# A change to a kernel

A Trainium2 kernel in Tile. Each change is traced through the code before it is run; then its result is given, and at the end why.

## The inputs

From the reference program:

~~~python
D_MODEL = 1024
BATCH = 1
SEQ = 512
DEPTH = 2
D_MIX = D_MODEL
SB_HEAD_DIM = 64
SB_HEADS = (D_MIX // 2) // SB_HEAD_DIM
SB_WIDTH = SB_HEADS * SB_HEAD_DIM
SB_BLOCK = 128
GLA_HEADS = 4
GLA_DV = (D_MIX // 2) // GLA_HEADS
GLA_DK = GLA_DV // 2
GLA_K_WIDTH = GLA_HEADS * GLA_DK
GLA_V_WIDTH = GLA_HEADS * GLA_DV
GLA_RANK = 16
GLA_GATE_NORM = 16.0
GLA_CHUNK = 64
D_IN_PROJ = 3 * SB_WIDTH + 2 * GLA_K_WIDTH + 2 * GLA_V_WIDTH + GLA_RANK
N_GROUPS = 4
EXPERTS_PER_GROUP = 8
TOP_K_IN_GROUP = 2
D_EXPERT = 256
N_MOD = 6
EPS = 1e-6
kernel_name = "hybrid_sb_gla_hmoe_adaln"
_drawn_inputs = setup_inputs
def setup_inputs(seed: int = 0) -> dict:
    key = jax.random.key(seed)
    ks = jax.random.split(key, 20)
    f32 = jnp.float32
    nrm = lambda k, shape, s: jax.random.normal(k, shape, f32) * s
    L, D = DEPTH, D_MODEL
    return {
        "x": nrm(ks[0], (BATCH, SEQ, D), 1.0),
        "c": nrm(ks[1], (BATCH, D), 1.0),
        "w_ada": nrm(ks[2], (L, D, N_MOD * D), 0.5 * D ** -0.5),
        "b_ada": nrm(ks[3], (L, N_MOD * D), 0.02),
        "norm_mix": 1.0 + nrm(ks[4], (L, D), 0.02),
        "norm_ffn": 1.0 + nrm(ks[5], (L, D), 0.02),
        "w_in": nrm(ks[6], (L, D, D_IN_PROJ), D ** -0.5),
        "w_gk2": nrm(ks[7], (L, GLA_RANK, GLA_K_WIDTH), GLA_RANK ** -0.5),
        "b_gk": 2.0 + nrm(ks[8], (L, GLA_K_WIDTH), 0.1),
        "q_gain": 1.0 + nrm(ks[9], (L, SB_HEAD_DIM), 0.02),
        "k_gain": 1.0 + nrm(ks[10], (L, SB_HEAD_DIM), 0.02),
        "gla_gain": 1.0 + nrm(ks[11], (L, GLA_DV), 0.02),
        "w_out": nrm(ks[12], (L, D_MIX, D), D_MIX ** -0.5),
        "w_router_grp": nrm(ks[13], (L, D, N_GROUPS), D ** -0.5),
        "b_router_grp": nrm(ks[14], (L, N_GROUPS), 0.01),
        "w_router_exp": nrm(ks[15], (L, D, N_GROUPS * EXPERTS_PER_GROUP), D ** -0.5),
        "b_router_exp": nrm(ks[16], (L, N_GROUPS * EXPERTS_PER_GROUP), 0.01),
        "w_gate": nrm(ks[17], (L, N_GROUPS, EXPERTS_PER_GROUP, D, D_EXPERT), D ** -0.5),
        "w_up": nrm(ks[18], (L, N_GROUPS, EXPERTS_PER_GROUP, D, D_EXPERT), D ** -0.5),
        "w_down": nrm(ks[19], (L, N_GROUPS, EXPERTS_PER_GROUP, D_EXPERT, D), D_EXPERT ** -0.5),
    }
def setup_inputs(seed=0):
    import zlib
    import numpy as np
    out = dict(_drawn_inputs(seed))
    spreads = {}
    factors = {'norm_mix': 4.057,
     'norm_ffn': 3.149,
     'b_gk': 3.142,
     'q_gain': 8.0,
     'k_gain': 7.466,
     'gla_gain': 7.547,
     'b_router_grp': 5.635,
     'b_router_exp': 4.292}
    for name, (base, spread) in spreads.items():
        noise = np.random.default_rng([zlib.crc32(name.encode()), seed]).standard_normal(out[name].shape)
        drawn = base * np.exp(spread * noise) if base else spread * noise
        out[name] = __import__('jax').numpy.asarray(drawn.astype(out[name].dtype))
    for name, factor in factors.items():
        out[name] = (out[name] * factor).astype(out[name].dtype)
    return out
~~~

## The kernel

This version passes the check below. Parts that the changes do not touch are left out, as marked.

~~~python
import math
from contextlib import ExitStack
import concourse.bass as bass
import concourse.tile as tile
from concourse import mybir
from concourse.bass import ds
from concourse._compat import with_exitstack
F = mybir.dt.float32
R = mybir.dt.float32r
BF = mybir.dt.bfloat16
I32 = mybir.dt.int32
U32 = mybir.dt.uint32
AF = mybir.ActivationFunctionType
OP = mybir.AluOpType
AX = mybir.AxisListType
PSUM = bass.MemoryType.PSUM
D, S, L = 1024, 512, 2
P = 128
NT, KT = S // P, D // P
EPS = 1e-6
SBW, GKW, GVW, RANK, NIN = 512, 256, 512, 16, 3088
NE, FE, CAP = 32, 256, 64
NX = 16
@with_exitstack
def hybrid_decoder_kernel(ctx, tc, x, c, w_ada, b_ada, norm_mix, norm_ffn, w_in, w_gk2, b_gk, q_gain,
# ... lines 26 to 28 left out
    const = ctx.enter_context(tc.tile_pool(name="const", bufs=1))
    tiny = ctx.enter_context(tc.tile_pool(name="tiny", bufs=2))
    dram = ctx.enter_context(tc.tile_pool(name="dram", bufs=1, space=bass.MemoryType.DRAM))
    V, A, G, T, SY = nc.vector, nc.scalar, nc.gpsimd, nc.tensor, nc.sync
    def slots(pool, tag, bufs, size):
        def get(shape, dt=F, name=None):
            n = 2 if dt == BF else 4
            for d in shape[1:]:
                n *= d
            assert n <= size, (tag, shape)
            return pool.tile(shape, dt, name=name or tag, tag=tag, bufs=bufs)
        return get
    xq = slots(const, "xq", 2, 8192)
    gts = slots(const, "gate_f", 1, 4096)
    small = slots(const, "junk", 1, 1024)
    rowt = slots(const, "row", 2, 2048)
    psum = [None]
    def psum_pool(name):
        if psum[0]:
            psum[0].__exit__(None, None, None)
        psum[:] = [tc.tile_pool(name=name, bufs=1, space=PSUM, reuse_waits="tile")]
        psum.append(psum[0].__enter__())
    def bank(name, tag, bufs, shape=None):
        return psum[1].tile(shape or [P, 512], F, name=name, tag=tag, bufs=bufs)
    def acc(name="acc"):
        return bank(name, "acc", 4)
    def att(name="att"):
        return bank(name, "att", 3)
    def misc(name="misc", shape=None):
        return bank(name, "misc", 1, shape)
    def mm(o, a, b, start, stop):
        T.matmul(o, a, b, start=start, stop=stop, skip_group_check=True)
    def pm(o, a, b, start, stop):
        tc.keep_in_program_order(T.matmul(o, a, b, start=start, stop=stop, skip_group_check=True))
    def keep_warm(b, n):
        ps = bank("warm", "y", 2)
        for _ in range(n):
            pm(ps[:, 0:b.shape[-1]], ident, b, True, True)
    def kept_dma(eng, o, a):
        tc.keep_in_program_order(eng.dma_start(o, a))
    def along(src, offset, n):
        return bass.AP(tensor=src.tensor, offset=src.offset + offset, ap=[[0, P], [1, n]])
    def split(src, hi, lo, eng=V):
        A.activation(hi, src, AF.Copy)
        eng.tensor_tensor(lo, src, hi.bitcast(F), op=OP.subtract)
    def rsqrt(o, a, eps, eng=A):
        V.tensor_scalar(a, a, eps, None, op0=OP.add)
        t = tiny.tile(list(o.shape), F, name="newton")
        if eng is A:
            A.activation(t, a, AF.Ln)
            A.activation(o, t, AF.Exp, scale=-0.5)
        else:
            tc.keep_in_program_order(eng.tensor_tensor(o, a, neg_half[:, 0:o.shape[1]], op=OP.pow))
        V.tensor_tensor(t, o, o, op=OP.mult)
        V.scalar_tensor_tensor(t, t, -0.5, a, op0=OP.mult, op1=OP.mult)
        V.scalar_tensor_tensor(o, t, 1.5, o, op0=OP.add, op1=OP.mult)
    def load_x(src, eng):
        xt = []
        v = src.rearrange("(t p) d -> p t d", p=P)
        for i in range(2):
            t = xq([P, 2, D], name="x")
            eng.dma_start(t, v[:, 2 * i:2 * i + 2])
            xt.append(t)
        return xt
    def dump(name, ap):
        if dbg is not None and name in dbg:
            SY.dma_start(dbg[name], ap)
# ... lines 96 to 100 left out
    ident = const.tile([P, P], F, name="ident")
    V.tensor_scalar(ident, jp, 0.0, None, op0=OP.is_equal)
    nU = const.tile([P, P], R, name="nU")
    V.tensor_scalar(nU, jp, 0.0, -1.0, op0=OP.is_le, op1=OP.mult)
    n1 = const.tile([P, P], R, name="n1")
    V.tensor_scalar(n1, jp, 0.0, -1.0, op0=OP.mult, op1=OP.add)
    after = const.tile([P, P], F, name="after")
    V.tensor_scalar(after, jp, 0.0, None, op0=OP.is_gt)
    negm = const.tile([P, P], F, name="negm")
    V.tensor_scalar(negm, jp, 0.0, -30000.0, op0=OP.is_le, op1=OP.mult)
    ones = const.tile([P, P], F, name="ones")
    V.memset(ones, 1.0)
    neg_half = const.tile([P, NT], F, name="neg_half")
    V.memset(neg_half, -0.5)
    after_b = const.tile([P, P], BF, name="after_b")
    V.tensor_copy(after_b, after)
    ones_b = const.tile([P, P], BF, name="ones_b")
    V.memset(ones_b, 1.0)
    glam = const.tile([P, P], F, name="glam")
# ... lines 120 to 127 left out
    iota = const.tile([P, 256], F, name="iota")
    V.tensor_copy(iota, io_i)
    iota16, iota144 = const.tile([P, 8], F, name="iota16"), const.tile([P, NE], F, name="iota144")
# ... lines 131 to 134 left out
    tok = const.tile([P, NT], F, name="tok")
    V.tensor_copy(tok, tok_i)
    sid_i = ints[:, 384:400]
    G.iota(sid_i, pattern=[[P, NE // 2]], base=0, channel_multiplier=1)
    sid = const.tile([P, NE // 2], F, name="sid")
    V.tensor_scalar(sid, sid_i, -1.0, None, op0=OP.mult)
    thr_i = ints[:, 400:407]
    G.iota(thr_i, pattern=[[CAP, 7]], base=CAP, channel_multiplier=0)
    thr = const.tile([P, 7], F, name="thr")
    V.tensor_copy(thr, thr_i)
    reset = const.tile([P, 8, 64], BF, name="reset")
    V.memset(reset, 1.0)
    V.memset(reset[:, :, 0:1], 0.0)
    cT = const.tile([P, KT], F, name="cT")
    SY.dma_start(cT, c.rearrange("o (p k) -> p (o k)", k=KT))
    rows = rowt([100, P], name="rows")
    def load_rows():
        for l in range(L):
            for i in range(2):
                r = 32 * l + 16 * i
                kept_dma(SY, rows[r:r + 16], b_ada[l, 3 * D * i:3 * D * i + 2 * D].rearrange("(r p) -> r p", p=P))
        kept_dma(SY, rows[64:80], norm_mix.rearrange("l (k p) -> (l k) p", p=P))
        kept_dma(SY, rows[80:96], norm_ffn.rearrange("l (k p) -> (l k) p", p=P))
        kept_dma(SY, rows[96:100], b_gk.rearrange("l (g p) -> (l g) p", p=P))
        ps = misc("cols")
        T.transpose(ps[:, 0:100], rows, ident[0:100, 0:100])
        V.tensor_copy(cols, ps[:, 0:100])
    def log_exp():
        tc.keep_in_program_order(A.preload_act_table_set("natural_log_exp_and_others"))
    log_exp()
    cs = ints[:, 640:896].bitcast(F).rearrange("p (k m) -> p k m", k=KT)
    ct1 = const.tile([P, KT], F, name="ct1")
    A.activation(ct1, cT, AF.Exp, scale=-1.0)
    A.activation(ct1, ct1, AF.Ln, bias=1.0)
    A.activation(ct1, ct1, AF.Exp, scale=-1.0)
    tc.keep_in_program_order(V.tensor_tensor(ct1, ct1, cT, op=OP.mult))
    V.tensor_copy(cs, ct1[:, :, None].to_broadcast([P, KT, 32]))
    xs = dram.tile([S, D], F, name="xs")
    xg = dram.tile([S, D], F, name="xg")
    mod = [const.tile([P, 6, KT], F, name=f"mod{l}") for l in range(L)]
    gates, gms = {}, {}
    cols = const.tile([P, 100], F, name="cols")
    bias_r = cols[:, 0:64].rearrange("p (l i k) -> p l i k", l=L, i=4)
    norm_r = cols[:, 64:96].rearrange("p (i l k) -> p i l k", i=2, l=L)
    bgk = cols[:, 96:100]
    halves = {}
    def ada(l, c0, n, raw, bank, tails=None):
        vec, half = c0 // D, c0 % D // 512
        src = w_ada[l].rearrange("(p k) n -> p k n", k=KT)
        ws, m = {}, 1024 // n
        for k in range(0, KT, m):
            w = raw([P, m, n], name="wada")
            (kept_dma if tails is None else lambda e, *a: e.dma_start(*a))(SY, w, src[:, k:k + m, c0:c0 + n])
            for i in range(m):
                ws[k + i] = w[:, i]
        yield
        row = rowt([P, n], name="row")
        if tails is None:
            ps = bank("ada")
            for k in range(KT):
                mm(ps[32 * (k % 4):32 * (k % 4) + 32, 0:n], cs[:, k, :], ws[k], k < 4, k >= 4)
            A.copy(row, ps[:, 0:n])
            yield
            ps = bank("adaT")
            for i in range(n // P):
                mm(ps[:, i:i + 1], row[:, P * i:P * i + P], sel[:, 0:1], i == 0, True)
            modulation(l, vec, slice(c0 % D // P, (c0 % D + n) // P), ps)
            yield
            return
        if vec in (2, 5) and not half:
            gates[l, vec] = (gts if vec == 5 else gms[l])([P, D])
            kept_dma(G, gates[l, vec], along(b_ada, l * 6 * D + vec * D, D))
        V.tensor_scalar(row, ws[0], ct1[:, 0:1], None, op0=OP.mult)
        for k in range(1, KT):
            if k % 3 == 0:
                yield
            V.scalar_tensor_tensor(row, ws[k], ct1[:, k:k + 1], row, op0=OP.mult, op1=OP.add)
        yield
        if vec in (2, 5):
            ps = bank("adaT")
            mm(ps, ones, row, True, True)
            g = gates[l, vec][:, 512 * half:512 * half + 512]
            V.tensor_tensor(g, ps, g, op=OP.add)
            yield
        elif half:
            tails.append(tail(l, vec, [halves.pop((l, vec)), row], bank))
        else:
            halves[l, vec] = row
    def modulation(l, vec, k, ps):
        ffn, scale = vec // 3, vec % 3
        m = mod[l][:, 2 * ffn + 1 - scale, k]
        V.tensor_tensor(m, ps[:, 0:k.stop - k.start], bias_r[:, l, 2 * ffn + scale, k], op=OP.add)
        if scale:
            V.scalar_tensor_tensor(m, m, 1.0, norm_r[:, ffn, l, k], op0=OP.add, op1=OP.mult)
            V.tensor_scalar(m, m, math.sqrt(D), None, op0=OP.mult)
    def tail(l, vec, rows, bank):
        ps = bank("sums")
        for h in range(2):
            mm(ps[64 * h:64 * h + 64], ones[:, 0:64], rows[h], True, True)
        A.copy(rows[1], ps)
        v = dram.tile([2, 512], F, name=f"sums{l}{vec}")
        G.dma_start(v, rows[1][0::64])
        yield
        kp = const.tile([KT, P], F, name="kp", tag="kp")
        G.dma_start(kp, v.rearrange("h (k p) -> (h k) p", p=P))
        yield
        yield
        ps = bank("modT")
        T.transpose(ps[:, 0:KT], kp, ident[0:KT, 0:KT])
        modulation(l, vec, slice(0, KT), ps)
        yield
    def square(ss, xt, tt, q):
        junk = small([P, 512], BF, name="junk")
        A.activation(junk, xt[tt // 2][:, tt % 2, 512 * q:512 * q + 512], AF.Square, accum_out=ss[:, q, tt:tt + 1])
    def inv_rms(ss, eng=A):
        rs = tiny.tile([P, NT], F, name="rs")
        sm = tiny.tile([P, NT], F, name="sm")
        V.tensor_tensor(sm, ss[:, 0], ss[:, 1], op=OP.add)
        rsqrt(rs, sm, D * EPS, eng)
        return rs
    def mixer(l, xt, ss, x_src, pool, later):
        kq = slots(pool, "kq", 5, 2048)
        shl = slots(pool, "shl", 7, 2048)
        two_ = slots(pool, "two", 2, 2048)
        ws_ = slots(pool, "ws", 6, 2048)
        hts = slots(pool, "hT", 3, 8192)
        gl = slots(pool, "gl", 6, 2048)
        val = slots(pool, "val", 5, 4096)
        whl = slots(pool, "whl", 6, 2048)
        raw = slots(pool, "raw", 4, 4096)
        s2 = slots(pool, "s2", 4, 2048)
        mixs = slots(pool, "mix", 6, 4096)
        htx = slots(pool, "hX", 1, 8192)
        gms[l] = slots(pool, "gate_m", 1, 4096)
        for get, n in ((kq, 512), (shl, 512), (two_, 512), (ws_, 512), (hts, 2048), (gl, 512), (val, 1024), (whl, 512),
                       (raw, 1024), (s2, 512), (mixs, 1024), (htx, 2048)):
            G.memset(get([P, n], name="place")[:, 0:1], 0.0)
        first = {}
        if l == 0:
            for k in range(0, KT, 2):
                first[k] = [ada(l, vec * D + P * k, 256, mixs, misc) for vec in (1, 0)]
            xt = [xq([P, 2, D], name="x") for _ in range(2)]
            for tt in range(NT):
                kept_dma(SY, xt[tt // 2][:, tt % 2], x_src[P * tt:P * tt + P, :])
            load_rows()
            for g in first[0]:
                next(g)
        wv = w_in[l].rearrange("(k p) n -> p k n", p=P)
        wo = w_out[l].rearrange("(k p) n -> p k n", p=P)
        gain = const.tile([P, 2], F, name="gain", tag="gain")
        for i, g in enumerate((q_gain, k_gain)):
            for h in range(2):
                G.dma_start(gain[64 * h:64 * h + 64, i:i + 1], g[l].rearrange("(d o) -> d o", o=1))
        V.tensor_scalar(gain[:, 1:2], gain[:, 1:2], 8.0, None, op0=OP.mult)
        glag = const.tile([P, P], F, name="glag", tag="glag")
        G.dma_start(glag, along(gla_gain, l * P, P))
        wg2 = const.tile([RANK, GKW], F, name="wg2", tag="wg2")
        G.dma_start(wg2, w_gk2[l])
        lrT = const.tile([RANK, S], F, name="lrT", tag="lrT")
# ... lines 294 to 297 left out
        pin = tiny.tile([P, 1], F, name="pin")
        A.copy(pin, ss[:, 0, 0:1])
        tc.keep_in_program_order(A.preload_act_table_set("natural_log_exp_and_others"))
        rs = inv_rms(ss, G if l else A)
        xn = []
        for tt in range(NT):
            t = xt[tt // 2][:, tt % 2]
            xn.append(t if l == 0 else mixs([P, D], name="xn"))
            V.tensor_scalar(xn[tt], t, rs[:, tt:tt + 1], None, op0=OP.mult)
        if l:
            for i in range(2):
                kept_dma(G, xs[256 * i:256 * i + 256].rearrange("(t p) d -> p t d", p=P), xt[i])
        hh = [htx([P, 4, S], R, name="hh"), hts([P, 4, S], R, name="hh")]
        hl = [hts([P, 4, S], R, name="hl") for _ in range(2)]
        def transposed(k):
            for g in first.get(k, ()):
                for _ in g:
                    pass
            ps = att("hT")
            for tt in range(NT):
                T.transpose(ps[:, P * tt:P * tt + P], xn[tt][:, P * k:P * k + P], ident)
            hf = s2([P, S], name="hf")
            V.tensor_scalar(hf, ps, mod[l][:, 0, k:k + 1], mod[l][:, 1, k:k + 1], op0=OP.mult, op1=OP.add)
            split(hf, hh[k // 4][:, k % 4], hl[k // 4][:, k % 4])
        mixt = {}
        def mixed(i):
            if i // 2 not in mixt:
                if i // 2 == 3:
                    t = htx([P, 2, 2, S], R, name="mixhl")
                    mixt[3] = (t[:, 0], t[:, 1])
                else:
                    mixt[i // 2] = (mixs([P, 2, S], R, name="mixh"), mixs([P, 2, S], R, name="mixl"))
            h, lo = mixt[i // 2]
            return h[:, i % 2], lo[:, i % 2]
# ... lines 332 to 334 left out
        def advance():
            c = chains.pop(0)
            if next(c, "end") != "end":
                chains.append(c)
        def project(cols, n, nb, finish, feature=False, lead=False):
            held, parts, banks = {}, {}, []
            def load(k):
                if k % 2 == 0:
                    if lead and k:
                        for g in first.get(k, ()):
                            next(g)
                    t = raw([P, 2, n], name="raw")
                    at = 0
                    for start, w in cols:
                        SY.dma_start(t[:, :, at:at + w], wv[:, k:k + 2, start:start + w])
                        at += w
                    held[k], held[k + 1] = t[:, 0], t[:, 1]
            def prep(k):
                if lead:
                    transposed(k)
                parts[k] = [whl([P, n], R, name="whl") for _ in range(2)]
                split(held.pop(k), *parts[k], G if k % 3 else V)
            def run(k):
                if k == 0:
# ... lines 359 to 361 left out
                for i, b in enumerate(banks):
                    t = slice(P * i, P * i + P)
                    if feature:
                        ops = [(wh[:, t], h), (wl[:, t], h), (wh[:, t], lo)]
                        o = b
                    else:
                        ops = [(h[:, t], wh), (h[:, t], wl), (lo[:, t], wh)]
                        o = b[:, :n]
# ... lines 370 to 373 left out
            for k in range(KT):
                steps.append((2 if n * nb >= 2048 else 1, lambda k=k: load(k), lambda k=k: prep(k), lambda k=k: run(k)))
        sbv, sbq, sbr = {}, {}, {}
        def sb_qk(g):
            def finish(banks):
                qk = sbq[g] = xq([P, NT, 8, 64], name="qk")
                so = tiny.tile([P, NT, 8], F, name="sqk")
                ss = tiny.tile([P, NT, 8], F, name="ssq")
                for tt in range(NT):
                    (A.copy if tt % 2 else V.tensor_copy)(qk[:, tt].rearrange("p a d -> p (a d)"), banks[tt])
                for tt in range(NT):
                    sq = s2([P, 8, 64], name="sq")
# ... lines 386 to 392 left out
        def sb_v(g):
            n = 256 + RANK * g
            def finish(banks):
# ... lines 396 to 399 left out
                if g:
                    lr = tiny.tile([P, NT, RANK], F, name="lr")
                    for tt in range(NT):
                        V.tensor_copy(lr[:, tt], banks[tt][:, 256:n])
                    ps = misc("lrT")
                    for tt in range(NT):
                        mm(ps[0:RANK, P * tt:P * tt + P], lr[:, tt], ident, tt == 0, True)
                    V.tensor_copy(lrT, ps[0:RANK, :])
                    dump(f"lrT{l}", lrT)
            project([(2 * SBW + 256 * g, 256)] + ([(NIN - RANK, RANK)] if g else []), n, NT, finish)
        scored = 0
        def sb_attend(g):
# ... lines 412 to 414 left out
            def head(hd):
                two = [two_([P, NT, 2, 64]) for _ in range(2)]
                for i in (1, 0):
                    c = 4 * i + hd
                    V.tensor_tensor(two[i], qk[:, :, c:c + 1, :].to_broadcast([P, NT, 2, 64]),
                                    sbr[g][:, :, c:c + 1, None].to_broadcast([P, NT, 2, 64]), op=OP.mult)
                ps = misc("kT")
                for tt in range(NT):
                    T.transpose(ps[:, P * tt:P * tt + P], two[1][:, tt].rearrange("p a d -> p (a d)"), ident)
                ks = kq([P, S], R, name="ks")
                A.activation(ks, ps, AF.Copy, scale=gain[:, 1:2])
                V.scalar_tensor_tensor(ks[64:128], ps[64:128], gain[64:128, 1:2], ks[64:128].bitcast(F),
                                       op0=OP.mult, op1=OP.subtract)
                ps = misc("qT")
                for tt in range(NT):
                    T.transpose(ps[:, P * tt:P * tt + P], two[0][:, tt].rearrange("p a d -> p (a d)"), ident)
# ... lines 431 to 484 left out
            def values(pr):
                v = sbv[g]
                po = misc("pv")
                for n, (j, u, q0, c0) in enumerate(seg):
                    for i in range(2):
                        hd = 2 * pr + i
                        mm(po[64 * i:64 * i + 64, q0:512], v[:, j, 64 * hd:64 * hd + 64],
                           kept[hd][4][u][:, c0:c0 + 512 - q0], n == 0, n == 3)
                split(po, *mixed(2 * g + pr))
                done.add(2 * g + pr)
# ... lines 495 to 513 left out
        def gla_gates(g, q, k):
# ... lines 515 to 528 left out
            dec = tiny.tile([P, 8], F, name="dec")
# ... lines 530 to 541 left out
        def gla_qk(g):
            def finish(banks):
                q = gl([P, S], name="gq")
                k = gl([P, S], name="gk")
                A.copy(q, banks[0])
                V.tensor_copy(k, banks[1])
                chains.append(gla_gates(g, q, k))
            project([(3 * SBW + P * g, P), (3 * SBW + GKW + P * g, P)], 256, 2, finish, feature=True)
        def gla_vr(g):
            def finish(banks):
                gv = val([P, NT, 2, P], name="gv")
                gr = val([P, NT, 2, P], name="gr")
                for tt in range(NT):
                    A.copy(gv[:, tt].rearrange("p h d -> p (h d)"), banks[tt][:, 0:256])
                    V.tensor_copy(gr[:, tt].rearrange("p h d -> p (h d)"), banks[tt][:, 256:512])
                gvr[g] = (gv, gr)
                chains.append(gla_attend(g))
            project([(3 * SBW + 2 * GKW + 256 * g, 256), (3 * SBW + 2 * GKW + GVW + 256 * g, 256)], 512, NT, finish)
        def gla_attend(g):
# ... lines 561 to 606 left out
            for h in range(2):
# ... lines 608 to 617 left out
                so, ss = tiny.tile([P, NT], F, name="oso"), tiny.tile([P, NT], F, name="oss")
# ... lines 619 to 624 left out
            for h in range(2):
                ps = misc("oT")
                for tt in range(NT):
                    T.transpose(ps[:, P * tt:P * tt + P], gr[:, tt, h], ident)
# ... lines 629 to 632 left out
        def out_project(ks, cch):
            held, parts, banks = {}, {}, []
            cols = slice(512 * cch, 512 * cch + 512)
            def load(n):
                if n % 2 == 0:
                    t = raw([P, 2, 512], name="raw")
                    SY.dma_start(t, wo[:, ks[n]:ks[n] + 2, cols])
                    held[n], held[n + 1], held[n, "raw"] = t[:, 0], t[:, 1], t
            def prep(n):
                if not xr:
                    xr.extend(load_x(x_src, G))
                if n % 2 == 0:
                    t = held[n, "raw"]
                    G.tensor_tensor(t, t, gates[l, 2][:, None, cols].to_broadcast([P, 2, 512]), op=OP.mult)
                parts[n] = (whl([P, 512], R, name="wh"), whl([P, 512], R, name="wl"))
                split(held.pop(n), *parts[n], G if n % 2 else V)
            def product(n, tt):
                mh, ml = mixed(ks[n])
                wh, wl = parts[n]
                t = slice(P * tt, P * tt + P)
                for j, (a, m) in enumerate(((mh[:, t], wh), (mh[:, t], wl), (ml[:, t], wh))):
                    mm(banks[tt], a, m, n == 0 and j == 0, n == len(ks) - 1 and j == 2)
            def add(tt):
                xc = xr[tt // 2][:, tt % 2, cols]
                V.tensor_tensor(xc, banks[tt], xc, op=OP.add)
                if ks[-1] == KT - 1:
                    square(ss, xr, tt, cch)
# ... lines 660 to 695 left out
        ss = tiny.tile([P, 2, NT], F, name="ss")
        for i, (weight, _, _, run) in enumerate(steps):
# ... lines 698 to 710 left out
            if i >= 12:
                paid += 0.8 if l else 1
                while paid >= 1:
                    paid -= 1
                    next(later, None)
        for _ in later:
# ... lines 717 to 719 left out
    def router_weights(l, s2):
        for i in (2, 3):
            v = dram.tile([D], F, name=f"mod{l}{i}")
            G.dma_start(v.rearrange("(k p) -> p k", p=P), mod[l][:, i])
            G.dma_start(mod[l][:, i + 2], v.rearrange("(p k) -> p k", k=KT))
        wr = const.tile([P, KT, 36], F, name="wr", tag="wr")
        kept_dma(G, wr[:, :, 0:4], w_router_grp[l].rearrange("(k p) n -> p k n", p=P))
        kept_dma(G, wr[:, :, 4:36], w_router_exp[l].rearrange("(k p) n -> p k n", p=P))
        lc = const.tile([P, 36], F, name="lc", tag="lc")
# ... lines 729 to 733 left out
        V.reduce_sum(sums, t.rearrange("p k e -> p e k"), axis=AX.X)
        ps = misc("lc")
        mm(ps[:, 0:36], ones, sums, True, True)
        V.tensor_tensor(lc, ps[:, 0:36], lc, op=OP.add)
        V.tensor_tensor(wr, wr, mod[l][:, 2, :, None].to_broadcast([P, KT, 36]), op=OP.mult)
        route[l] = [wr, lc, None]
    def logits(l, xt, ks, s2):
        wr, lc, lg = route[l]
        if lg is None:
            lg = route[l][2] = misc("lg", [P, NT, 36])
        for k in ks:
            ps = att("xT")
            for tt in range(NT):
                T.transpose(ps[:, P * tt:P * tt + P], xt[tt // 2][:, tt % 2, P * k:P * k + P], ident)
            t = s2([P, S], name="xT")
            (A.copy if k % 2 else V.tensor_copy)(t, ps)
            for tt in range(NT):
                mm(lg[:, tt], t[:, P * tt:P * tt + P], wr[:, k], tt == 0 and k == 0, k == KT - 1)
    def logits_of(l, xt, tt, s2):
        wr, lc, lg = route[l]
        ps = att("xT")
        for k in range(4, KT):
            T.transpose(ps[:, P * (k - 4):P * (k - 3)], xt[tt // 2][:, tt % 2, P * k:P * k + P], ident)
        t = s2([P, S], name="xT")
        (A.copy if tt % 2 else V.tensor_copy)(t, ps)
        for k in range(4, KT):
            mm(lg[:, tt], t[:, P * (k - 4):P * (k - 3)], wr[:, k], False, k == KT - 1)
    def moe(l, xt, ss, pool):
        wgu = slots(pool, "wgu", 4, 16384)
        wd = slots(pool, "wd", 4, 8192)
        g4 = slots(pool, "gT", 4, 4096)
        rows_ = slots(pool, "rows", 4, 4096)
        ot = slots(pool, "o", 2, 2048)
        ohl = slots(pool, "ohl", 4, 2048)
        ohs = slots(pool, "ohT", 2, 2048)
        s2 = slots(pool, "s2", 2, 2048)
        s1 = slots(pool, "s1", 4, 1024)
        queue = [(0, 0), (0, 1), (0, 2), (0, 3), (1, 0), (1, 1), (1, 2), (1, 3)]
        for i in range(4, NE, 2):
            queue += [(0, i), (0, i + 1), (1, i), (1, i + 1)]
        loaded = {}
        def load_expert(which, src):
            if which:
                t = wd([P, 2048], name="wd")
                SY.dma_start(t, src(w_down).rearrange("(p k) n -> p (k n)", p=P))
            else:
                t = wgu([P, 2, 2048], name="wgu")
                for h, w in enumerate((w_gate, w_up)):
                    SY.dma_start(t[:, h], src(w).rearrange("(p k) n -> p (k n)", p=P))
            return t
        def load_weights(n):
            for _ in range(min(n, len(queue))):
                w, e = queue.pop(0)
                loaded[w, e] = load_expert(w, lambda src: src[l, e // 8, e % 8])
        load_weights(8)
        wr, lc, lg = route.pop(l)
        rs = inv_rms(ss)
        for tt in range(NT):
            xn = rows_([P, KT, P], name="xn")
            A.activation(xn, xt[tt // 2][:, tt % 2].rearrange("t (p k) -> t k p", k=KT), AF.Copy, scale=rs[:, tt:tt + 1])
            kept_dma(G, xg[P * tt:P * tt + P, :], xn.rearrange("t k p -> t (k p)"))
        def t3(n, name, dt=F):
            return pool.tile([P, NT, n], dt, name=name)
        def b3(ap, n):
            return ap.to_broadcast([P, NT, n])
        def ib(n, src=iota):
            return src[:, None, 0:n].to_broadcast([P, NT, n])
        lo = t3(36, "lo")
        for tt in range(NT):
            V.scalar_tensor_tensor(lo[:, tt], lg[:, tt], rs[:, tt:tt + 1], lc, op0=OP.mult, op1=OP.add)
        dump(f"lo{l}", lo)
        psum_pool(f"psum_moe{l}")
        def first_max(v, n, name):
            m, d, oh, ix = t3(1, name + "m"), t3(n, name + "d"), t3(n, name + "oh"), t3(1, name + "ix")
            V.reduce_max(m, v, axis=AX.X)
            V.tensor_tensor(d, v, b3(m, n), op=OP.subtract)
            V.scalar_tensor_tensor(oh, d, 0.0, ib(n, iota16), op0=OP.is_ge, op1=OP.mult)
            V.tensor_reduce(ix, oh, axis=AX.X, op=OP.min)
            if name != "b":
                V.tensor_tensor(oh, ib(n, iota16), b3(ix, n), op=OP.is_equal)
            return m, d, ix, oh
        _, ge, gi, go = first_max(lo[:, :, 0:4], 4, "g")
        pick = pool.tile([P, NT, 8, 4], F, name="pick")
        V.tensor_tensor(pick, lo[:, :, 4:36].rearrange("p t (g e) -> p t e g", g=4),
                        go[:, :, None, :].to_broadcast([P, NT, 8, 4]), op=OP.mult)
        sl = t3(8, "sl")
        V.reduce_sum(sl, pick, axis=AX.X)
        m1, _, i1, o1 = first_max(sl, 8, "a")
        s2nd = t3(8, "s2nd")
        V.scalar_tensor_tensor(s2nd, o1, -3.0e38, sl, op0=OP.mult, op1=OP.add)
        m2, _, i2, _ = first_max(s2nd, 8, "b")
        eid = t3(2, "eid")
        ex = pool.tile([P, NT, 2, NE], F, name="ex")
        for k, ix in ((0, i1), (1, i2)):
            V.scalar_tensor_tensor(eid[:, :, k:k + 1], gi, 8.0, ix, op0=OP.mult, op1=OP.add)
            V.tensor_tensor(ex[:, :, k], ib(NE, iota144), b3(eid[:, :, k:k + 1], NE), op=OP.is_equal)
        both = t3(NE, "both", BF)
        V.tensor_tensor(both, ex[:, :, 0], ex[:, :, 1], op=OP.add)
        exn = pool.tile([P, NT * 2, NE], F, name="exn")
        V.tensor_tensor(exn.rearrange("p (t k) e -> p t (k e)", k=2), ex.rearrange("p t k e -> p t (k e)"),
                        tok[:, :, None].to_broadcast([P, NT, 2 * NE]), op=OP.mult)
        keep_warm(lo.rearrange("p t e -> p (t e)"), 10)
        rk = misc("rk", [P, NT + 1, NE])
        for tt in range(NT + 1):
            for t2 in range(min(tt + 1, NT)):
                pm(rk[:, tt], after_b if t2 == tt else ones_b, both[:, t2], tt == 0, t2 == min(tt, NT - 1))
        keep_warm(lo.rearrange("p t e -> p (t e)"), 6)
        pos = t3(2, "pos")
        tmp = pool.tile([P, NT, 2, NE], F, name="tmp")
        n_e = pool.tile([P, NE], F, name="n_e")
        V.tensor_tensor(tmp, ex, rk[:, 0:NT, None, :].to_broadcast([P, NT, 2, NE]), op=OP.mult)
        V.reduce_sum(pos, tmp, axis=AX.X)
        slot, far = t3(2, "slot"), t3(2, "far")
        V.scalar_tensor_tensor(slot, eid, float(CAP), pos, op0=OP.mult, op1=OP.add)
# ... lines 848 to 852 left out
        def numbered(ps, idx):
            none = tiny.tile(list(idx.shape), F, name="none")
            V.tensor_scalar(none, ps, 0.0, 65536.0, op0=OP.is_equal, op1=OP.mult)
            V.scalar_tensor_tensor(idx, ps, -1.0, none, op0=OP.add, op1=OP.add)
        def fetch(idx):
            r = rows_([P, D], name="rows")
            G.indirect_dma_start(r, None, xg[:, :], bass.IndirectOffsetOnAxis(ap=idx, axis=0),
                                 bounds_check=S - 1, oob_is_err=False)
            return r
        def gather(fetched):
            n = P * len(fetched)
            gT = []
            def make():
                for k2 in range(KT // 2):
                    if k2 % 2 == 0:
                        gT.append(g4([P, 4, n], name="gT"))
                    ps = bank("g", "g", 2)
                    for k in (2 * k2, 2 * k2 + 1):
                        if k % 2:
                            yield
                        for j, r in enumerate(fetched):
                            at = n * (k % 2) + P * j
                            tc.keep_in_program_order(T.transpose(ps[:, at:at + P], r[:, P * k:P * k + P], ident))
                    for k in (2 * k2, 2 * k2 + 1):
                        src = ps[:, n * (k % 2):n * (k % 2) + n]
                        m, b = mod[l][:, 4, k:k + 1], mod[l][:, 5, k:k + 1]
                        o = gT[k // 4][:, k % 4]
                        if k % 2:
                            A.activation(o, src, AF.Identity, scale=m, bias=b)
                        else:
                            V.tensor_scalar(o, src, m, b, op0=OP.mult, op1=OP.add)
                    yield
            return gT, make()
        def hidden(gT, c0, ws):
            n = len(ws)
            gu = bank("gu", "gu", 1)
            for k in range(KT):
                for i in range(n):
                    pm(gu[64 * i:64 * i + 64].rearrange("p (h f) -> p h f", h=2),
                       gT[k // 4][:, k % 4, c0 + 64 * i:c0 + 64 * i + 64],
                       ws[i][:, :, 256 * k:256 * k + 256], k == 0, k == KT - 1)
                yield
# ... lines 895 to 901 left out
        def turn(hs):
            ps = misc("hsT")
            for j in range(2):
                tc.keep_in_program_order(T.transpose(ps[:, P * j:P * j + P], hs[:, j::2], ident))
            hT = s1([P, 2, P], name="hT")
            A.copy(hT, ps[:, 0:256].rearrange("p (j s) -> p j s", j=2))
            return hT
        def down(hT, ws, i=None):
# ... lines 910 to 912 left out
            if i == NE // 2 - 1:
                last = wgu([P, 2, 2, 512], R, name="last")
            for q in range(2):
                pd = bank("d", "d", 2)
                for j in range(2):
                    for e in range(n):
                        pm(pd[64 * e:64 * e + 64], hT[:, j, 64 * e:64 * e + 64],
                           ws[e][:, D * j + 512 * q:D * j + 512 * q + 512], j == 0, j == 1)
                o = ot([P, 512], name="o")
                gate = gates[l, 5][r, 512 * q:512 * q + 512]
                if i is None:
                    V.tensor_tensor(o[r], pd[r], gate, op=OP.mult)
                    parts.append(o)
                else:
                    V.scalar_tensor_tensor(o, pd, cws[:, i:i + 1], gate, op0=OP.mult, op1=OP.mult)
                    if last is not None:
                        hi, lo = last[:, q, 0], last[:, q, 1]
                    else:
                        hi, lo = ohl([P, 512], R, name="ohi"), ohl([P, 512], R, name="olo")
                    A.activation(hi, o, AF.Copy)
                    (G if last is None else V).tensor_tensor(lo, o, hi.bitcast(F), op=OP.subtract)
                    parts.append((hi, lo))
            return parts
        def add(tt, q, ps, last):
            xc = xt[tt // 2][:, tt % 2, 512 * q:512 * q + 512]
            V.tensor_tensor(xc, ps, xc, op=OP.add)
            if last:
                if l < L - 1:
                    square(ss, xt, tt, q)
                else:
                    SY.dma_start(out[0, P * tt:P * tt + P, 512 * q:512 * q + 512], xc)
        def places(i):
            o1 = s2([P, S], name="o1")
            V.tensor_scalar(o1, slots_row[:, 0], sid[:, i:i + 1], None, op0=OP.is_equal)
            oT = ohs([P, S], R, name="oT")
            V.scalar_tensor_tensor(oT, slots_row[:, 1], sid[:, i:i + 1], o1, op0=OP.is_equal, op1=OP.add)
            return oT
        units = [(tt, q) for tt in range(NT) for q in range(2)]
        def combine(u, oT, parts):
            tt, q = units[u]
            ps = bank("y", "y", 2)
            for j in range(2):
                pm(ps, oT[:, P * tt:P * tt + P], parts[q][j], j == 0, j == 1)
            add(tt, q, ps, False)
        def combine_last(pairs):
            order = [units[u] for u in (0, 2, 4, 6, 1, 3, 5, 7)]
            tags = [("y", 2), ("y", 2), ("g", 2), ("g", 2), ("gu", 1), ("misc", 1), ("d", 2), ("d", 2)]
            ps = {}
            def unit(n, u):
                tt, q = order[u]
                if n == 0:
                    ps[u] = bank("y", *tags[u])
                oT, parts = pairs[n]
                for j in range(2):
                    pm(ps[u], oT[:, P * tt:P * tt + P], parts[q][j], n == 0 and j == 0, n == 1 and j == 1)
                if n:
                    add(tt, q, ps[u], True)
# ... lines 970 to 974 left out
        def spread(slot, slot0):
            sb = tiny.tile([P, NT, 2], F, name="sb")
# ... lines 977 to 982 left out
            V.tensor_tensor(o[0], o[0], o[1], op=OP.add)
            ps = misc("spT")
            for tt in range(NT):
                T.transpose(ps[:, P * tt:P * tt + P], o[0][:, tt], ident)
            wT = ohs([P, S], name="wT")
            A.copy(wT, ps)
            return wT
        def add_rows(wT, o, n):
            for tt in range(NT):
                for q in range(2):
                    ps = bank("y", "y", 2)
                    mm(ps, wT[0:n, P * tt:P * tt + P], o[q][0:n], True, True)
                    add(tt, q, ps, True)
        over, xcnt = t3(2, "over"), pool.tile([P, 1], I32, name="xcnt")
        xei, xslot = pool.tile([P, NX + 1], I32, name="xei"), pool.tile([P, 1], F, name="xslot")
        def overflow_lists():
            cmp = s2([P, NE, 7], name="cmp")
            V.tensor_tensor(cmp, n_e[:, :, None].to_broadcast([P, NE, 7]), thr[:, None, :].to_broadcast([P, NE, 7]), op=OP.is_gt)
            extra = pool.tile([P, NE], F, name="extra")
            V.reduce_sum(extra, cmp, axis=AX.X)
            upto = pool.tile([P, NE], F, name="upto")
            V.tensor_tensor_scan(upto, ones[:, 0:NE], extra, 0.0, op0=OP.mult, op1=OP.add)
            base = pool.tile([P, NE], F, name="base")
            V.tensor_tensor(base, upto, extra, op=OP.subtract)
            cq = pool.tile([P, NT, 2, 7], F, name="cq")
# ... lines 1008 to 1023 left out
            xe = pool.tile([P, NX + 1], F, name="xe")
# ... lines 1025 to 1028 left out
            V.memset(xslot, 0.0)
        ohp = [ohl([P, NT, 2, CAP], name="ohp") for _ in range(2)]
        for h in range(2):
            places_h = pos.rearrange("p t k -> p (t k)")[:, NT * h:NT * h + NT, None, None]
            tc.keep_in_program_order(V.tensor_tensor(ohp[h], iota[:, None, None, 0:CAP].to_broadcast([P, NT, 2, CAP]),
                                                     places_h.to_broadcast([P, NT, 2, CAP]), op=OP.is_equal))
        def by_slot(values, name):
            lst = misc(name, [P, NE])
            for i in range(NT * 2):
                pm(lst, ohp[i // NT][:, i % NT].rearrange("p a s -> p (a s)"), values[:, i], i == 0, i == NT * 2 - 1)
            return lst.rearrange("p (i a) -> p i a", a=2)
        idx = pool.tile([P, NE // 2], I32, name="idx")
        nv = by_slot(exn, "nv")
        for a in range(2):
            numbered(nv[64 * a:64 * a + 64, :, a], idx[64 * a:64 * a + 64])
# ... lines 1044 to 1064 left out
        cws = pool.tile([P, NE // 2], F, name="cws")
        slots_row = pool.tile([P, 2, S], F, name="slots_row")
        def weights_by_slot():
            lv = by_slot(exw, "lst")
            V.tensor_copy(cws[0:64], lv[0:64, :, 0])
            V.tensor_copy(cws[64:128], lv[64:128, :, 1])
            for k in range(2):
                ps = bank("slots", "y", 2)
                dg = ot([P, NT, P], name="dg")
                V.tensor_tensor(dg, ident[:, None, :].to_broadcast([P, NT, P]),
                                slot[:, :, k:k + 1].to_broadcast([P, NT, P]), op=OP.mult)
                for tt in range(NT):
                    pm(ps[:, P * tt:P * tt + P], n1.bitcast(F), dg[:, tt], tt == 0, True)
                A.copy(slots_row[:, k], ps)
        gT, rest = gather(fetched[0:2])
        for _ in rest:
            pass
        hs = None
        for i in range(NE // 2):
            while not {(0, 2 * i), (0, 2 * i + 1)} <= set(loaded):
                load_weights(1)
            if i % 2 == 0:
                now = gT
                if i < NE // 2 - 2:
                    gT, rest = gather(fetched[i + 2:i + 4])
                    fetched += [fetch(idx[:, j:j + 1]) for j in range(i + 4, min(i + 6, NE // 2))]
            if i:
                part = places(i - 1), down(hT, [loaded.pop((1, e)) for e in (2 * i - 2, 2 * i - 1)], i - 1)
            *_, hs = hidden(now, P * (i % 2), [loaded.pop((0, e)) for e in (2 * i, 2 * i + 1)])
            load_weights(4)
            if i == 1:
                overflow_lists()
# ... lines 1097 to 1112 left out
        for _ in end:
            pass
        with tc.For_i(0, n_x, 1):
            ei = nc.values_load(xei[0:1, 0:1], engines=[mybir.EngineType.SP], min_val=0, max_val=NE - 1)
            def one(src):
                return src[l].rearrange("g e a b -> (g e) a b")[ds(ei, 1)].rearrange("e a b -> (e a) b")
            wx = [load_expert(w, one) for w in range(2)]
            nx = misc("nx", [P, 1])
            sb = tiny.tile([P, NT, 2], F, name="sb")
            V.tensor_scalar(sb, over, xslot, None, op0=OP.subtract)
            for tt in range(NT):
                o = [s2([P, P], name="at") for _ in range(2)]
                for k in range(2):
                    V.tensor_scalar(o[k], iota[:, 0:P], sb[:, tt, k:k + 1], None, op0=OP.is_equal)
                V.tensor_tensor(o[0], o[0], o[1], op=OP.add)
                mm(nx, o[0], tok[:, tt:tt + 1], tt == 0, tt == NT - 1)
            ix = tiny.tile([P, 1], I32, name="ix")
            numbered(nx, ix)
            gT, rest = gather([fetch(ix)])
            for _ in rest:
                pass
            wT = spread(over, xslot)
            *_, hs = hidden(gT, 0, [wx[0]])
            add_rows(wT, down(turn(hs), [wx[1]]), CAP)
            sh1 = tiny.tile([P, NX], I32, name="sh1")
            V.tensor_copy(sh1, xei[:, 1:])
            V.tensor_copy(xei[:, 0:NX], sh1)
            V.tensor_scalar(xslot, xslot, float(CAP), None, op0=OP.add)
    psum_pool("psum_mixer0")
    ctx.callback(lambda: psum[0].__exit__(None, None, None))
    xt, ss = None, tiny.tile([P, 2, NT], F, name="ss")
    for l in range(L):
        if l:
            psum_pool(f"psum_mixer{l}")
        with tc.tile_pool(name=f"mixer{l}", bufs=1, reuse_waits="tile") as pool:
            raw = slots(pool, "raw", 4, 4096)
            def later(s2, l=l, raw=raw):
                tails, left = [], 2
                for ll, j in [(l, j) for j in range(4, 12)] + [(l + 1, j) for j in range(4) if l + 1 < L]:
                    for _ in ada(ll, 512 * j, 512, raw, misc, tails):
                        yield
                        if tails and next(tails[0], "end") == "end":
                            tails.pop(0)
                            left -= 1
                            if left == 0:
                                router_weights(l, s2)
                for t in tails:
                    yield from t
            xt, ss = mixer(l, xt, ss, x[0] if l == 0 else xs[:, :], pool, later)
            dump(f"mix{l}", xt[0])
        if stop == f"mixer{l}":
            return
        with tc.tile_pool(name=f"moe{l}", bufs=1, reuse_waits="tile") as pool:
            moe(l, xt, ss, pool)
            dump(f"moe{l}", xt[0])
        if stop == f"moe{l}":
            return
_INS = ['x', 'c', 'w_ada', 'b_ada', 'norm_mix', 'norm_ffn', 'w_in', 'w_gk2', 'b_gk', 'q_gain', 'k_gain', 'gla_gain',
        'w_out', 'w_router_grp', 'b_router_grp', 'w_router_exp', 'b_router_exp', 'w_gate', 'w_up', 'w_down']
_OUTS = [((1, S, D), 'float32')]
def kernel(**inputs):
# ... lines 1174 to 1180 left out
    for name in _INS:
        a = _np.ascontiguousarray(inputs[name])
        arrays[f"in_{name}_dram"] = a
        args.append(nc.dram_tensor(f"in_{name}_dram", a.shape, _mybir.dt.from_np(a.dtype), kind="ExternalInput").ap())
    for i, (shape, dtype) in enumerate(_OUTS):
        dt = _mybir.dt.from_np(_np.dtype(dtype))
        args.append(nc.dram_tensor(f"out_{i}_dram", shape, dt, kind="ExternalOutput").ap())
# ... lines 1188 to 1192 left out
~~~

## The check

Each version is built for the chip and then run in the instruction-level simulator with its race detector on. The run must end, and the outputs must be finite and agree with the reference within bounds. A version can fail by a data race, a semaphore race, a deadlock, NaN or inf, wrong values, a read of memory that it has not written, or a refusal by the build. The simulator fills memory that was never written with NaN and refuses most reads of bytes that still belong to an earlier tile. Tile gives a tile its slot at its first write; tiles of one tag take their slots in the order in which the code first writes them, while other ready work may be reordered; a deadlock over slots is found when the kernel is built. The race detector takes semaphore waits and drains, with what follows from them, as order. Queue order serves between TensorE's matmuls and transposes, except in the row-tile case below; on another engine it does not order a compute instruction's write after an earlier compute instruction's read, whatever the distance. It also counts as data races, when nothing orders them, two engines on one PSUM bank and 32-partition quadrant, reads included; two matmuls from different row tiles of one tiling mode into one bank and quadrant; and two Pool instructions in which different Q7 cores both read or both write the same 16 partitions, the cores being counted from each operand's start partition. A wait on an engine's compute instruction covers its earlier compute instructions. Most reads of SBUF or PSUM bytes last written under another tensor's name are refused, padding included.

## Change 1, to the kernel above

~~~diff
--- before.py
+++ after.py
@@ -41,7 +41,6 @@
     xq = slots(const, "xq", 2, 8192)
     gts = slots(const, "gate_f", 1, 4096)
     small = slots(const, "junk", 1, 1024)
-    rowt = slots(const, "row", 2, 2048)
     psum = [None]
     def psum_pool(name):
         if psum[0]:
@@ -147,8 +146,8 @@
     V.memset(reset[:, :, 0:1], 0.0)
     cT = const.tile([P, KT], F, name="cT")
     SY.dma_start(cT, c.rearrange("o (p k) -> p (o k)", k=KT))
-    rows = rowt([100, P], name="rows")
     def load_rows():
+        rows = rowt[0]([100, P], name="rows")
         for l in range(L):
             for i in range(2):
                 r = 32 * l + 16 * i
@@ -172,13 +171,13 @@
     xs = dram.tile([S, D], F, name="xs")
     xg = dram.tile([S, D], F, name="xg")
     mod = [const.tile([P, 6, KT], F, name=f"mod{l}") for l in range(L)]
-    gates, gms = {}, {}
+    gates, gms, rowt = {}, {}, {}
     cols = const.tile([P, 100], F, name="cols")
     bias_r = cols[:, 0:64].rearrange("p (l i k) -> p l i k", l=L, i=4)
     norm_r = cols[:, 64:96].rearrange("p (i l k) -> p i l k", i=2, l=L)
     bgk = cols[:, 96:100]
     halves = {}
-    def ada(l, c0, n, raw, bank, tails=None):
+    def ada(l, c0, n, raw, bank, at, tails=None):
         vec, half = c0 // D, c0 % D // 512
         src = w_ada[l].rearrange("(p k) n -> p k n", k=KT)
         ws, m = {}, 1024 // n
@@ -188,7 +187,7 @@
             for i in range(m):
                 ws[k + i] = w[:, i]
         yield
-        row = rowt([P, n], name="row")
+        row = rowt[at]([P, n], name="row")
         if tails is None:
             ps = bank("ada")
             for k in range(KT):
@@ -266,13 +265,14 @@
         mixs = slots(pool, "mix", 6, 4096)
         htx = slots(pool, "hX", 1, 8192)
         gms[l] = slots(pool, "gate_m", 1, 4096)
+        rowt[l] = slots(pool, "row", 2, 2048)
         for get, n in ((kq, 512), (shl, 512), (two_, 512), (ws_, 512), (hts, 2048), (gl, 512), (val, 1024), (whl, 512),
-                       (raw, 1024), (s2, 512), (mixs, 1024), (htx, 2048)):
+                       (raw, 1024), (s2, 512), (mixs, 1024), (htx, 2048), (rowt[l], 512)):
             G.memset(get([P, n], name="place")[:, 0:1], 0.0)
         first = {}
         if l == 0:
             for k in range(0, KT, 2):
-                first[k] = [ada(l, vec * D + P * k, 256, mixs, misc) for vec in (1, 0)]
+                first[k] = [ada(l, vec * D + P * k, 256, mixs, misc, l) for vec in (1, 0)]
             xt = [xq([P, 2, D], name="x") for _ in range(2)]
             for tt in range(NT):
                 kept_dma(SY, xt[tt // 2][:, tt % 2], x_src[P * tt:P * tt + P, :])
@@ -759,18 +759,18 @@
         for k in range(4, KT):
             mm(lg[:, tt], t[:, P * (k - 4):P * (k - 3)], wr[:, k], False, k == KT - 1)
     def moe(l, xt, ss, pool):
-        wgu = slots(pool, "wgu", 4, 16384)
+        wgu = slots(pool, "wgu", 5, 16384)
         wd = slots(pool, "wd", 4, 8192)
-        g4 = slots(pool, "gT", 4, 4096)
+        g4 = slots(pool, "gT", 3, 4096)
         rows_ = slots(pool, "rows", 4, 4096)
         ot = slots(pool, "o", 2, 2048)
         ohl = slots(pool, "ohl", 4, 2048)
-        ohs = slots(pool, "ohT", 2, 2048)
+        ohs = slots(pool, "ohT", 1, 2048)
         s2 = slots(pool, "s2", 2, 2048)
         s1 = slots(pool, "s1", 4, 1024)
-        queue = [(0, 0), (0, 1), (0, 2), (0, 3), (1, 0), (1, 1), (1, 2), (1, 3)]
-        for i in range(4, NE, 2):
-            queue += [(0, i), (0, i + 1), (1, i), (1, i + 1)]
+        queue = [(0, 0), (0, 1), (0, 2), (0, 3), (1, 0), (1, 1), (0, 4), (1, 2), (1, 3)]
+        for i in range(0, NE, 2):
+            queue += [(0, e) for e in (i + 5, i + 6) if e < NE] + [(1, e) for e in (i + 4, i + 5) if e < NE]
         loaded = {}
         def load_expert(which, src):
             if which:
@@ -785,7 +785,7 @@
             for _ in range(min(n, len(queue))):
                 w, e = queue.pop(0)
                 loaded[w, e] = load_expert(w, lambda src: src[l, e // 8, e % 8])
-        load_weights(8)
+        load_weights(9)
         wr, lc, lg = route.pop(l)
         rs = inv_rms(ss)
         for tt in range(NT):
@@ -829,7 +829,7 @@
             V.tensor_tensor(ex[:, :, k], ib(NE, iota144), b3(eid[:, :, k:k + 1], NE), op=OP.is_equal)
         both = t3(NE, "both", BF)
         V.tensor_tensor(both, ex[:, :, 0], ex[:, :, 1], op=OP.add)
-        exn = pool.tile([P, NT * 2, NE], F, name="exn")
+        exn = ohl([P, NT * 2, NE], name="exn")
         V.tensor_tensor(exn.rearrange("p (t k) e -> p t (k e)", k=2), ex.rearrange("p t k e -> p t (k e)"),
                         tok[:, :, None].to_broadcast([P, NT, 2 * NE]), op=OP.mult)
         keep_warm(lo.rearrange("p t e -> p (t e)"), 10)
@@ -944,7 +944,7 @@
         def places(i):
             o1 = s2([P, S], name="o1")
             V.tensor_scalar(o1, slots_row[:, 0], sid[:, i:i + 1], None, op0=OP.is_equal)
-            oT = ohs([P, S], R, name="oT")
+            oT = (rows_ if i == NE // 2 - 1 else ohs)([P, S], R, name="oT")
             V.scalar_tensor_tensor(oT, slots_row[:, 1], sid[:, i:i + 1], o1, op0=OP.is_equal, op1=OP.add)
             return oT
         units = [(tt, q) for tt in range(NT) for q in range(2)]
@@ -1149,7 +1149,7 @@
             def later(s2, l=l, raw=raw):
                 tails, left = [], 2
                 for ll, j in [(l, j) for j in range(4, 12)] + [(l + 1, j) for j in range(4) if l + 1 < L]:
-                    for _ in ada(ll, 512 * j, 512, raw, misc, tails):
+                    for _ in ada(ll, 512 * j, 512, raw, misc, l, tails):
                         yield
                         if tails and next(tails[0], "end") == "end":
                             tails.pop(0)
~~~

### Trace

1. The diff, in order.
 - `rowt` (tag "row", 2 x 2048 B) leaves `const` and becomes a dict. `rowt[l]` is made in each mixer pool and gets a `place` memset.
 - `rows` is now created inside `load_rows` from `rowt[0]`.
 - `ada` gains `at`; both callers pass `l`.
 - In `moe`, "wgu" goes 4 to 5, "gT" 4 to 3, "ohT" 2 to 1.
 - The queue is rebuilt and the first load is 9.
 - `exn` moves to tag "ohl".
 - `places(15)` takes its `oT` from `rows_`.

2. Names. `rowt` is bound beside `gates, gms`, after `def load_rows` but before any call. `rowt[l] = slots(...)` precedes both the place loop and `load_rows()`. The calls `ada(..., mixs, misc, l)` and `ada(..., raw, misc, l, tails)` match `(l, c0, n, raw, bank, at, tails=None)`. No printed line still calls `rowt(...)` directly.

3. Lifetime of the row tiles. Does a row made in mixer 0 for layer 1 outlive its pool? `later` covers `(l+1, j)` for j = 0..3, which are vec 0 and vec 1, halves 0 and 1. Each half 0 is popped from `halves` by its half 1, and `for t in tails: yield from t` finishes the tails. `for _ in later` in the mixer drains everything before the pool closes. `tail` reads `rows[1]` by DMA into `v`, also inside. Nothing crosses into `moe`, so the move holds.

4. Order on the "row" tag in layer 0: `place` (G, column 0), then `rows` (SY DMAs), then the rows of the `first` generators. The `next(g)` in the mixer stops at the first yield, before `row` exists. `rows` is written in full on partitions 0..99 (64 + 16 + 16 + 4), transposed, and freed. Two slots carry this. In layer 1 the sequence is `place`, then one row per `ada`, at most two held by `halves` and a tail, as many as there were slots in the old pool. The extra place tile has no reader and frees at once.

5. The queue. The first 9 are (0,0..3), (1,0), (1,1), (0,4), (1,2), (1,3): five wgu tiles and four wd tiles, exactly the slots. Then i=0 gives (0,5),(0,6),(1,4),(1,5), i=2 gives (0,7),(0,8),(1,6),(1,7), i=24 gives (0,29),(0,30),(1,28),(1,29), i=26 gives (0,31),(1,30),(1,31), i=28 and 30 give nothing. Total 9 + 13*4 + 3 = 64, each expert once.

6. Trips of the expert loop. Trip 0 uses wgu 0,1, then loads 5 and 6 into their slots; wd 4,5 wait for `down` of pair 0, issued in trip 1 before `hidden` of pair 1. Can the SY queue block itself there? `hidden(1)` needs experts 2,3 (first batch) and `hidden(2)` needs 4 and 5, both ahead of the waiting wd loads. In trip 7, `loaded` has wgu up to 18 and pair 7 needs 14,15; the batch loads 19,20 and wd 18,19, the latter needing wd 14,15, freed by the `down` in trip 8. `hidden(9)` needs 18,19, with 19 ahead of those wd loads. Batch 12 brings 29,30, batch 13 brings (0,31),(1,30),(1,31), so trip 15 finds 30 and 31. The `while` never loads extra. No cycle.

7. `last = wgu([P, 2, 2, 512])` is 8192 B of 16384. It is the 33rd wgu tile and needs an old expert's slot, read before pair 15. The loop's `load_expert` comes later. Closed.

8. "gT" with three slots. A `gather` of two row tiles fills two tiles of 4096 B. `now` keeps two until the second `hidden` of the pair of trips, and the next gather wants two more. Its first takes slot 3; its second needs `now[0]`, last read by `hidden` at `c0 = 128`. The driving of `rest` lies in the partly omitted loop lines. Suppose all of it is traced in the even trip. The transposes for k2=2 and k2=3 use the two "g" banks, whose previous contents (k2=0,1) were copied into the free third slot. The PE therefore passes both and reaches the next `hidden`, which does not need the delayed copies; those copies are not pinned to program order. If `rest` is split over two trips, `hidden` comes first anyway. The start fills two tiles before the loop with all three free. Neither reading yields a cycle.

9. "ohT" with one slot. `places(i-1)` in trip i writes it; `combine` reads it through the PE. `combine_last` takes two pairs, 14 and 15, alive together: pair 14 stays in "ohT", pair 15 uses `rows_` by `i == NE // 2 - 1`. The combining of earlier parts is in omitted lines; nothing printed keeps an earlier part. `spread` uses "ohT" once per loop trip, after `for _ in end`, and `add_rows` reads it before the next trip.

10. `oT` in `rows_` is 2048 B of 4096. The "rows" sequence is 4 `xn`, 16 fetches, then this tile, then `fetch(ix)`. The last gather is built at i = 12 for tiles 14 and 15 and is read by `hidden(14)` and `hidden(15)`, so its transposes come before `places(15)`. The slot is free and V writes all columns.

11. `exn` in "ohl" is 8*32*4 = 1024 B of 2048. Writes in order: exn, `ohp[0]`, `ohp[1]`, then `ohi`/`olo` from trip 1. `by_slot(exn, "nv")` is its printed reader, before any `down`. `ohp` is needed until `weights_by_slot`, which must precede `down` because it makes `cws` and `slots_row`. Even with the three alive one slot remains, and exn frees early. V writes exn in full and the PE reads it as fp32 with an fp32 `ohp`.

12. Space. The mixer's sum is unchanged: 4096 B move from const to pool. In `moe`: wgu +16384, gT -4096, ohT -2048, exn -1024, const row -4096, net +5120 B. Listed `moe` slots sum to 162 KiB (80+32+12+16+4+8+2+4+4). The mixer's are 168 KiB plus 4 for row over the same const. So `moe` has 10 KiB less in slots, against its own small tiles: `slots_row` 4096, `ex` 1024, `tmp` 1024, `lo` 576, `pick` 512 and others, roughly 10 KiB. The Trainium skill's SBUF page puts about 208 KiB at disposal. Tiles in omitted lines keep the total from being formed; this remains an open risk, with no printed overflow.

13. Weighing. No race arises: all new reuse goes through pool slots, and no PSUM bank or hand-placed wait changes. The riskiest new access is the second gT tile waiting on `now[0]`, closed by the two "g" banks and the unpinned copies; the single "ohT" slot is closed by the `rows_` choice for pair 15. The remaining doubt is SBUF space in `moe`, then a slot deadlock in the omitted loop lines. The forecast is a pass.

Verdict before the run: it passes the check (chance of passing: 77 in 100).

### Result

The version passed the check. It also gave the right result on a Trainium2 chip.

## Why change 1 passed

A near version deadlocked:

~~~text
DeadlockException: Deadlock detected!
Tile oT_5350 (needed by I-5351, InstTensorScalarPtr from kernel.py::948) is waiting for a slot of tag 'ohT' of pool 'moe0' (bufs=1); all of that tag's slots are held by oT_5289.
If the tiles on a line above must be live at the same time, raise bufs= for their tag or give some of them another tag.
  line 1188, in kernel: with _tile.TileContext(nc) as tc:
~~~

From that version to this one:

~~~diff
--- before.py
+++ after.py
@@ -945,5 +945,5 @@
             o1 = s2([P, S], name="o1")
             V.tensor_scalar(o1, slots_row[:, 0], sid[:, i:i + 1], None, op0=OP.is_equal)
-            oT = ohs([P, S], R, name="oT")
+            oT = (rows_ if i == NE // 2 - 1 else ohs)([P, S], R, name="oT")
             V.scalar_tensor_tensor(oT, slots_row[:, 1], sid[:, i:i + 1], o1, op0=OP.is_equal, op1=OP.add)
             return oT
~~~

The change cuts "ohT" to one slot: `ohs = slots(pool, "ohT", 1, 2048)`. That is enough while each `oT` is used up before the next `places` call. It is not enough at the end. `combine_last(pairs)` unpacks `oT, parts = pairs[n]`, starts each bank with pair 0 and stops it with pair 1 (`n == 1 and j == 1`), so the last two units' tiles are both handed to it. The line that keeps this right is `oT = (rows_ if i == NE // 2 - 1 else ohs)([P, S], R, name="oT")`: the tile of unit 15 takes a "rows" slot, 2048 B of 4096, after the 4 `xn` tiles and 16 fetches of that tag.

The near version differs only there and calls `ohs` for every unit. Its message says `oT_5350` waits for a slot of "ohT" (bufs=1), held by `oT_5289`. The message does not give the units, but the repair changes only the tile of `i == NE // 2 - 1` and the deadlock is gone, so `oT_5350` is the tile of unit 15; the holder of the one slot is then the tile before it, that of unit 14. The lines that call `combine_last` are left out. The deciding rule comes from the message and the stated Tile rule: a tile needs a slot at its first write, and tiles of one tag that must be live at the same time need a slot each. That build gave no program; the complete version passed the simulator and also gave the right result on a chip.

The trace in hindsight. The forecast was right. Step 9 decided it: one "ohT" slot, two pairs alive in `combine_last`, unit 15 sent to `rows_`; the near version's message confirms it. Step 10 closes the other side, the free "rows" slot. The counts hold on recounting: 64 queue entries, 162 KiB of `moe` slots, 172 KiB for the mixer, a net growth of 5120 B. Step 8 rested on the left-out lines that drive `rest`; steps 9 and 11 rested partly on left-out lines around the combining and the call of `weights_by_slot`; step 12 gave its small tiles as an estimate. The pass settles the space doubt and the slot-deadlock doubts for "gT", "ohl" and "wgu". Step 13 put "gT" ahead of "ohT" as the riskiest place; no run shows a "gT" failure.

To carry over. When a tag is cut to one slot, look beyond the steady loop for an end phase that takes two of its tiles together, and check that one of them has another tag whose slots are free by then.
